# A change to a kernel

A Trainium2 kernel in raw Bass. Each change is traced through the code before it is run; then its result is given, and at the end why.

## The inputs

From the reference program:

~~~python
D_MODEL = 2048
BATCH = 1
SEQ = 256
DEPTH = 1
ALPHA = (2.0 * DEPTH) ** 0.25
BETA = (8.0 * DEPTH) ** -0.25
LN_EPS = 1e-5
RMS_EPS = 1e-5
SSD_D_INNER = 2 * D_MODEL
SSD_HEAD_DIM = 64
SSD_N_HEADS = SSD_D_INNER // SSD_HEAD_DIM
SSD_N_GROUPS = 8
SSD_HEADS_PER_GROUP = SSD_N_HEADS // SSD_N_GROUPS
SSD_D_STATE = 128
SSD_CONV_W = 4
SSD_CONV_DIM = SSD_D_INNER + 2 * SSD_N_GROUPS * SSD_D_STATE
SSD_CHUNK = 128
GLA_N_HEADS = 4
GLA_D_KEY = D_MODEL // 2
GLA_D_VALUE = D_MODEL
GLA_HEAD_K = GLA_D_KEY // GLA_N_HEADS
GLA_HEAD_V = GLA_D_VALUE // GLA_N_HEADS
GLA_GATE_RANK = 16
GLA_GATE_NORMALIZER = 16.0
GLA_CHUNK = 64
D_FF = 4 * D_MODEL
IN_SPLIT_SIZES = (SSD_D_INNER, SSD_CONV_DIM, SSD_N_HEADS, GLA_D_KEY, GLA_D_KEY, GLA_D_VALUE, GLA_D_VALUE, GLA_GATE_RANK, D_MODEL, D_MODEL)
D_IN_PROJ = SSD_D_INNER + SSD_CONV_DIM + SSD_N_HEADS + 2 * GLA_D_KEY + 2 * GLA_D_VALUE + GLA_GATE_RANK + 2 * D_MODEL
_first_inputs = first_inputs
DEPTH_2 = 2
GRID_W = 64
def setup_inputs(seed=0):
    out = dict(first_inputs(seed))
    for name, value in second_inputs(seed + 1).items():
        if name != "x":
            out[name + "_2"] = value
    return out
def setup_inputs(seed=0):
    import zlib
    import numpy as np
    out = dict(_drawn_inputs(seed))
    spreads = {}
    factors = {'norm_pre_2': 4.485,
     'norm_post_2': 6.879,
     'a_q_norm_2': 8.0,
     'a_k_norm_2': 8.0,
     'b_q_norm_2': 8.0,
     'b_kv_norm_2': 8.0,
     'c_rpb_2': 8.0}
    for name, (base, spread) in spreads.items():
        noise = np.random.default_rng([zlib.crc32(name.encode()), seed]).standard_normal(out[name].shape)
        drawn = base * np.exp(spread * noise) if base else spread * noise
        out[name] = __import__('jax').numpy.asarray(drawn.astype(out[name].dtype))
    for name, factor in factors.items():
        out[name] = (out[name] * factor).astype(out[name].dtype)
    return out
~~~

## The kernel

This version passes the check below. Parts that the changes do not touch are left out, as marked.

~~~python
from contextlib import ExitStack
import numpy as np
import concourse.bass as bass
import concourse.mybir as mybir
F32 = mybir.dt.float32
F32R = mybir.dt.float32r
ALU = mybir.AluOpType
ACT = mybir.ActivationFunctionType
AX = mybir.AxisListType.X
P = 128
S = 256
NT = S // P
D = 2048
KT = D // P
# ... lines 15 to 22 stand in the diff
SSD_FIRST, SSD_PACE = 54, 26
GLA_PACE = 26
LOWER_FIRST = 8
SSD_IN = 2 * D
SSD_G, SSD_HG, SSD_P, SSD_N = 8, 8, 64, 128
SSD_H = SSD_G * SSD_HG
SQUARE = 32
CONV_W = 4
CONV_T = 2
TAP_RING = 2
WARM, FILL = 10, 3
FINE = 4
GLA_H, GLA_K, GLA_V, GLA_C, GLA_R = 4, 256, 512, 64, 16
FF = 4 * D
ALPHA = 2.0 ** 0.25
COL_Z = 0
COL_XBC = SSD_IN
COL_BC = COL_XBC + SSD_IN
COL_DT = COL_XBC + SSD_IN + 2 * SSD_G * SSD_N
COL_Q = COL_DT + SSD_H
COL_K = COL_Q + GLA_H * GLA_K
COL_V = COL_K + GLA_H * GLA_K
COL_G = COL_V + D
COL_GK = COL_G + D
COL_GATE = COL_GK + GLA_R
N_IN = COL_GATE + 2 * D
LAYERS = 2
HD = 128
A_H, A_KV, B_H, C_H = 8, 2, 4, 4
B_QL, B_KVL, B_ROPE = 512, 256, 64
GRID = 64
ROWS = S // GRID
WIN_R, WIN_C = 8, 16
UNIT_H = 4
UW = UNIT_H * HD
# ... lines 58 to 114 left out
class Block:
    def __init__(self, number, first, weight, x0, kts, n, kind, info, every):
# ... lines 117 to 119 left out
        self.pieces = max(1, kts // QK)
        self.per = min(QK, kts)
        self.last = first + self.pieces - 1
        self.order, self.tiles = list(range(self.pieces)), None
        self.before, self.ends, self.flush = [], False, False
        self.halved, self.own, self.turns = {}, None, {}
    def tile(self, q, k):
        n = self.order[q] * QK + k
# ... lines 128 to 186 left out
def tokens(t):
    return slice(t * P, (t + 1) * P)
# ... lines 189 to 192 left out
def weight_at(w, col, n):
    w = w.rearrange("(k p) n -> p k n", p=P)
    kts = min(QK, w.shape[1])
    return lambda q: [w[:, q * kts:(q + 1) * kts, col:col + n]]
def schedule(i):
# ... lines 198 to 224 left out
    into(COL_BC).before = [("start",)]
# ... lines 226 to 248 left out
    b.order = b.order[KT // QK:] + b.order[:KT // QK]
# ... lines 250 to 262 left out
    for f in range(FF // D):
        for j in range(NB):
            b = block(weight_at(i["w_up"][0], f * D + j * BLK, BLK), 0, KT, BLK, "hidden", f, j)
            if j < NB - 1:
                beside(b, "hidden", f, j, at=2 * KT // QK - 1)
# ... lines 268 to 276 left out
    for l in range(LAYERS):
# ... lines 278 to 298 left out
        up_q(LAT_Q, 0, HD)
        into2(C2_AG + UW)
        up_q(LAT_QR, HD, B_ROPE)
        for col in (C2_BG, C2_Q, C2_K, C2_V, C2_G):
            into2(col)
        sides.append((begin + 2 * KT // QK + DRAIN, "latents", (l,)))
        units = [("grouped", l, 0), ("grouped", l, 1), ("latent_unit", l), ("neighbour", l)]
        for n, (name, *info) in enumerate(units):
            sides.append((begin + UNIT_FIRST + n * UNIT_PACE, name, tuple(info)))
        first = A_H + B_H
        for j in range(NB):
            b = block(weight_at(i["w_out_2"][l][:first * P], j * BLK, BLK), KT, first, BLK, "sum",
                      ("heads", l), j, False, every=1)
        b.ends = True
        for j in range(NB):
            b = block(weight_at(i["w_out_2"][l][first * P:], j * BLK, BLK), KT + first, KT - first, BLK, "sum",
                      ("rest", l), j, True)
            if j == 0:
                beside(b, "post_begins", l, at=0)
        edge_of(2 + l, blocks[-2:])
    blocks[-1].ends = True
    sides.sort(key=lambda one: one[0])
    return blocks, sides
def emit(nc, ctx, values, i, out):
    tallies = []
    def tally(name, step=1):
        tallies.append(Tally(nc, ctx, name, values, step))
        return tallies[-1]
    def stage(name, engines="pe act dve"):
        made = Stage(nc, ctx, name, values, engines)
        tallies.extend(made.all)
        return made
    def sb(name, shape, dt=F32):
        return ctx.enter_context(nc.sbuf_tensor(name, shape, dt))
    def turned_scratch(name, n):
# ... lines 334 to 342 stand in the diff
    arena = sb("arena", [P, 14080])
    ident = sb("ident", [P, P])
    columns = sb("columns", [P, LAYERS, KT])
    bank = [ctx.enter_context(nc.psum_tensor(f"bank{b}", [P, BLK], F32)) for b in range(8)]
    class Room:
        def __init__(self, at=0):
            self.at = at
        def __call__(self, *shape):
            n = int(np.prod(shape))
            a = arena[:, self.at:self.at + n]
            self.at += n
            assert self.at <= arena.shape[1], self.at
            if len(shape) == 2:
                a = a.rearrange("p (a b) -> p a b", a=shape[0])
            if len(shape) == 3:
                a = a.rearrange("p (a b c) -> p a b c", a=shape[0], b=shape[1])
            return a
    before_proj = scratch("proj", [CONV_W - 1 + S, N_IN])
    dram = {
        "proj": before_proj[CONV_W - 1:, :],
        "shared": scratch("shared", [SSD_H + GLA_R, S]),
        "proj2": scratch("proj2", [S, N_IN2]),
        "latent": scratch("latent", [S, 2048]),
    }
    proj, proj2 = rows(dram["proj"]), rows(dram["proj2"])
    gated = rows(scratch("gated", [S, D]))
    heads_y = turned_scratch("heads_y", SSD_G - SSD_UPPER)
    heads_o = turned_scratch("heads_o", GLA_H)
    hidden_by_feature = [turned_scratch(f"hidden{f}", NB - 1) for f in range(FF // D)]
    by_feature = {("proj", COL_BC + j * BLK): None for j in range(2 * SSD_G * SSD_N // BLK)}
    by_feature.update({("proj", COL_Q + j * BLK): None for j in range(2 * GLA_H * GLA_K // BLK)})
    by_feature.update({("proj2", col): None for col in (C2_Q, C2_K)})
    by_feature.update({("latent", col): None for col in (LAT_Q, LAT_K)})
    by_feature = {at: turned_scratch(f"{at[0]}_{at[1]}", 1)[0] for at in by_feature}
    skew = scratch("skew", [C_H * DR, GRID, P])
# ... lines 378 to 384 stand in the diff
    drain_act = tally("drain_act")
    drain_dve = tally("drain_dve")
    stored = [tally(f"stored{n}", 16) for n in range(2)]
    branch_out = [tally(f"branch{n}_out", 16) for n in range(2)]
    load = [tally(f"load{n}", 16) for n in range(4)]
    half_in = [tally(f"half{n}_in", 16) for n in range(2)]
    gate_in = tally("gate_in", 16)
    hidden_out = [tally(f"hidden{n}_out", 16) for n in range(2)]
    hidden_in = [tally(f"hidden{n}_in", 16) for n in range(2)]
    total_in = tally("total_in", 16)
    columns_in = tally("columns_in", 16)
    bias_in = tally("bias_in", 16)
# ... lines 397 to 402 stand in the diff
    taps_in = [tally(f"taps{n}_in", 16) for n in range(TAP_RING)]
    mix_in = [tally(f"mix{n}_in", 16) for n in range(2)]
    other_in = tally("other_in", 16)
    side_out = tally("side_out", 16)
    out_done = tally("out_done", 16)
    result_out = tally("result_out", 16)
    start = stage("start", "act dve")
    shared = stage("shared", "pe act dve pool")
    ssd = stage("ssd")
    turned = stage("turned")
    gla = stage("gla")
    merge = stage("merge")
    total_up = stage("total", "act dve")
    edge = stage("edge")
    tail = tally("tail")
    hidden = stage("hidden", "pe act dve")
    unit = stage("unit")
    post = stage("post", "act dve")
    def both_landed(b):
        return [sent_off(c) for n in range(2) for c in [last_store(b, n)] if c is not None]
    def sent_off(c):
        return (branch_out if c.kind == "ssd_branch" else stored)[c.half][c.number]
    def last_store(b, half):
        done = [c for c in blocks[:b.number + 1] if c.half == half and c.kind in ("dram", "shared_in", "ssd_branch")]
        return done[-1] if done else None
    def store_before(b):
        return last_store(blocks[b.number - 1], b.half) if b.number else None
    def drained_by(b):
        if b.kind == "shared_in":
            return drain_act[b.number]
        return drain_dve[b.number] if b.own is None else edge.dve["sum", b.own, b.info[1], NT - 1]
    start_of = {}
    for b in blocks:
        start_of.setdefault((b.kind, *b.info), b)
    room = Room()
    xin = room(KT, S)
# ... lines 439 to 523 left out
            self.edge = room(P)
            self.parts = ((self.cq, self.gq, B_QL, 4), (self.ckv, self.gkv, B_KVL, 2))
    class LatentUnit:
        def __init__(self):
            room = Room(work2)
            self.q, self.k = room(B_H, S), room(B_H, S)
            self.qr, self.v = room(NT, B_H * B_ROPE), room(NT, B_H * HD)
            self.cos, self.sin = room(NT, B_ROPE), room(NT, B_ROPE)
            self.qt, self.kt, self.pt = room(B_H, S), room(B_H, S), room(UNIT_H, S)
            self.qpe, self.kpe = room(B_H // 2, S), room(1, S)
            self.pairs, self.twice = room(NT, B_H // 2, P), room(NT, P)
            self.tmp = room(B_H, B_ROPE)
            self.gate = room(NT, UW)
            self.probs = [four(self.q), four(self.qt)]
    class Neighbour:
        def __init__(self):
            room = Room(work2)
            self.q, self.k, self.v, self.gate = room(C_H, S), room(C_H, S), room(NT, UW), room(NT, UW)
            self.qt, self.kt, self.pt = room(C_H, S), room(C_H, S), room(UNIT_H, S)
            self.bias, self.mask = room(NT, C_H * S), room(NT, S)
            self.probs = [four(self.q), four(self.k)]
    ga, la, lu, nu = Grouped(), Latents(), LatentUnit(), Neighbour()
    def tensor():
        pe = nc.tensor
        def turn(b, source, n=4):
            for k in range(n):
                op = pe.transpose(bank[b][:, k * P:(k + 1) * P], source[:, k * P:(k + 1) * P], ident[:, :])
            return op
        def zeros(n):
            for _ in range(n):
                pe.matmul(bank[7][:, 0:P], drained[:, 1, 0, 0:P], drained[:, 1, 0, 0:P], start=True, stop=True)
        def at_start():
            pe.wait_ge(*start.dve["zeros"])
            zeros(WARM)
            pe.wait_ge(*start.dve["lo", 0])
# ... lines 559 to 573 stand in the diff
            pe.wait_ge(*ident_in[()])
            pe.wait_ge(*drain_act[start_of["shared_in",].number])
            for t in range(NT):
                op = pe.transpose(bank[6][:, t * SSD_H:(t + 1) * SSD_H], drained[0:SSD_H, 1, 0, tokens(t)],
                                  ident[0:SSD_H, 0:SSD_H])
            pe.wait_ge(*columns_in[LAYERS - 1])
            n = LAYERS * KT
            op = pe.transpose(bank[6][:, P:P + n], drained[0:n, 1, 1, 0:P], ident[0:n, 0:n])
            op.then_inc(*shared.pe("dt"))
            yield 13
            pe.wait_ge(*shared.dve["aa"])
            pe.wait_ge(*load[0]["shared"])
            n2 = NT * SSD_H
            pe.matmul(bank[4][:, 0:n2], tri, flat(tab[:, AA:AA + 2, :]), start=True, stop=True)
            pe.wait_ge(*shared.pool["ones"])
            pe.matmul(bank[5][:, 0:n2], ones, flat(tab[:, AA:AA + 2, :]), start=True, stop=True).then_inc(
                *shared.pe("cs"))
            yield 16
            pe.wait_ge(*shared.dve["cs"])
            pe.transpose(bank[6][:, 0:P], flat(tab[:, CS:CS + 2, :]), ident[:, :]).then_inc(*shared.pe("cst"))
        def ssd_group(g):
            yield SSD_STEP["cb"]
            pe.wait_ge(*ssd.act["conv", g, 1])
            if g == 0:
                pe.wait_ge(*shared.act["cst"])
            else:
                pe.wait_ge(*ssd.dve["both", g - 1])
            for t in range(NT):
                pe.matmul(bank[4][:, tokens(t)], cv[:, 0, tokens(t)], cv[:, 1, tokens(t)], start=True, stop=True)
            pe.matmul(bank[4][:, S:S + P], cv[:, 0, 0:P], cv[:, 1, P:2 * P], start=True, stop=True).then_inc(
                *ssd.pe("cb", g))
            yield SSD_STEP["y"]
            pe.wait_ge(*ssd.dve["xw", g])
            for t in range(NT):
                for h in range(SSD_HG):
# ... lines 609 to 622 left out
        def gla_head(h):
# ... lines 624 to 630 left out
            for t in range(NT):
                op = pe.matmul(bank[4][:, t * GLA_K:(t + 1) * GLA_K], lowt[0:GLA_R + 1, tokens(t)],
# ... lines 633 to 669 left out
        def turn_chunk(n, m):
            c, t = CHUNKS[m]
            if m >= 4:
                pe.wait_ge(*(edge.act["ht", n, m - 4] if n else edge.dve["lo", n, m - 4]))
# ... lines 674 to 690 left out
        def attend(key, at, q_of, k_of, value, probs, pt, gate, rotated=None):
# ... lines 692 to 696 left out
            for t in range(NT):
                for hh in range(UNIT_H):
                    op = pe.matmul(scores(t, hh), q_of(hh)[:, tokens(t)], k_of(hh),
# ... lines 700 to 702 left out
            for t in range(NT if rotated else 0):
                qpe, kpe = rotated
                for hh in (0, 2, 1, 3):
                    half = slice(hh // 2 * B_ROPE, (hh // 2 + 1) * B_ROPE)
                    op = pe.matmul(scores(t, hh), qpe[half, hh % 2, tokens(t)], kpe[half, 0, :], start=False,
# ... lines 708 to 765 left out
        def result(b):
            if b.kind == "gla_branch":
                j = b.info[0]
                for t in range(NT):
                    if j:
                        pe.wait_ge(*merge.dve["lo", j - 1, t])
                    pe.wait_ge(*merge.dve["merged", j, t])
                    turn(6 + t, merged[:, b.half, t, :]).then_inc(*merge.pe("turned", j, t))
            if b.kind == "hidden" and b.info[1] == NB - 1:
                f, j = b.info
                for t in range(NT):
                    pe.wait_ge(*(hidden.dve["lo", f - 1, j, t] if f else edge.dve["lo", 0, 4 + t]))
                    pe.wait_ge(*drain_dve[b.number])
                    turn(4 + t, hid[:, b.half, t, :]).then_inc(*hidden.pe("turned", f, j, t))
        def factor_ready(b, q, ts):
            k = q * QK // 4
            if b.number == 0 and q:
                pe.wait_ge(*start.dve["lo", q])
            begins = b.halved.get(0, ("", 0, 0))
            if begins[0] == "begin" and q % 2 == 0:
                pe.wait_ge(*edge.dve["lo", begins[1], CHUNKS.index((k, ts[-1]))])
            if b.kind == "sum" and b.info[1] == 0 and q % 2 == 0:
                what = b.info[0]
                if what[0] == "mix":
                    pe.wait_ge(*merge.dve["lo", k, 1])
                if what[0] == "down":
                    pe.wait_ge(*hidden.dve["lo", what[1], k, 1])
                if what[0] == "heads":
                    pe.wait_ge(*unit.dve["out_lo", what[1], *(("a", 0), ("a", 1), ("b", 0))[k], 1])
                if what[0] == "rest":
                    pe.wait_ge(*unit.dve["out_lo", what[1], "c", 0, 1])
            if b.kind == "ssd_branch" and b.info[0] == 0:
                k = 2 * b.order[q]
                if k < KT and k % 4 == 0:
                    pe.wait_ge(*ssd.dve["lo", k // 4, NT - 1])
                if k >= KT and k % 4 == 0:
                    pe.wait_ge(*turned.dve["lo", 2 * (k - KT) // 4 + 1])
            if b.kind == "gla_branch" and b.info[0] == 0 and q % 2 == 0:
                pe.wait_ge(*merge.dve["o_lo", 2 * k + 1])
            if b.kind == "dram" and b.info[0] == "latent" and b.info[1] in (LAT_Q, LAT_K) and q == 0:
                pe.wait_ge(*unit.dve["latent_lo", b.info[2], 1 if b.info[1] == LAT_K else 0, 1])
        def stream():
# ... lines 808 to 814 stand in the diff
                if q == 0 and ts[0] == 0:
                    for name, *info in b.before:
                        for _ in stages[name](*info):
                            pass
                    if b.number >= 2:
                        pe.wait_ge(*drained_by(blocks[b.number - 2]))
                if b.kind == "shared_in":
                    shared_columns(b, q)
                    beside.reach(p, b.every)
                    continue
                factor_ready(b, q, ts)
                if ts[0] == 0 and p >= FINE:
                    pe.wait_ge(*split_lo[p])
                for k in range(b.per):
                    xk = b.tile(q, k)
                    for t in ts:
                        if p < FINE:
# ... lines 832 to 840 stand in the diff
                    continue
                op.then_inc(*summed(p))
                if p == 0:
                    zeros(FILL)
                if b.number and q == b.drain_at and not (blocks[b.number - 1].flush or blocks[b.number - 1].own is not None):
                    result(blocks[b.number - 1])
                beside.reach(p, b.every)
                if q == b.pieces - 1:
                    if b.ends:
                        beside.finish()
                    if b.flush:
                        result(b)
        stream()
    def scalar():
        act = nc.scalar
# ... lines 856 to 869 stand in the diff
            return A(x_hi[:, x0:x0 + n, tokens(t)], full, ACT.Copy)
        def all_stored(b):
            for s in both_landed(b):
                act.wait_ge(*s)
        def root_of(st, key, ap):
            act.wait_ge(*st.dve[("recip", *key)])
            A(ap, ap, ACT.Sqrt).then_inc(*st.act("root", *key))
        def log1p_exp(st, key, to, e, u):
            act.wait_ge(*st.dve[("abs", *key)])
            A(e, e, ACT.Exp, scale=-1.0).then_inc(*st.act("exp", *key))
            act.wait_ge(*st.dve[("u", *key)])
            A(to, u, ACT.Ln).then_inc(*st.act("ln", *key))
        def at_start():
            for p in range(AHEAD):
                split_input(p)
                if p >= FINE:
                    convert(p)
                    continue
                act.wait_ge(*first_in[p][()])
                A(w_hi[:, p, 0, :], raw[:, p, 0, :], ACT.Copy).then_inc(*start.act("w_hi", p))
                act.wait_ge(*second_in[p][()])
                A(w_hi[:, p, 1, :], raw[:, p, 1, :], ACT.Copy).then_inc(*split_hi(p))
            act.dma_start(ident[:, :], i["identity"]).then_inc(*ident_in())
            yield
        def ssd_shared():
            yield 2
            act.wait_ge(*start.dve["lo", KT // QK - 1])
            act.dma_start(tri, i["causal"]).then_inc(*load[0]("tri"))
            act.dma_start(dt_bias, row_of(i["ssd_dt_bias"][0], SSD_H)).then_inc(*load[0]("dt_bias"))
            act.dma_start(alog, row_of(i["ssd_A_log"][0], SSD_H)).then_inc(*load[0]("alog"))
            act.dma_start(tab[:, DD, :], row_of(i["ssd_D"][0], SSD_H)).then_inc(*load[0]("shared"))
            yield 9
            log1p_exp(shared, (), flat(tab[:, DT:DT + 2, :]), flat(t_b), flat(t_c))
            act.wait_ge(*load[0]["shared"])
            A(alog, alog, ACT.Exp).then_inc(*shared.act("a"))
# ... lines 905 to 911 left out
            A(flat(t_b), bank[6][:, 0:P], ACT.Copy).then_inc(*shared.act("cst"))
            act.wait_ge(*shared.act.now)
            act.dma_start(decays, flat(t_b)).then_inc(*side_out("decays"))
        def ssd_group(g):
# ... lines 916 to 930 left out
            def taps(w):
                slot = w % TAP_RING
                act.dma_start(tap_u[:, slot, :, :], rows(before_proj[w:w + S, :])[
                    :, :, COL_XBC + g * CH:COL_XBC + (g + 1) * CH]).then_inc(*taps_in[slot](g, w))
                act.dma_start(tap_w[:, slot, :], row_of(i["taps"][g, w], CH)).then_inc(*taps_in[slot](g, w))
# ... lines 936 to 942 left out
            for c in range(CONV_T):
                A(cv[:, c, :], ut[:, c, 0:S], ACT.Copy, scale=cw[:, c, 0:1]).then_inc(*ssd.act("first", g, c))
# ... lines 945 to 966 left out
            A(cross, bank[4][:, S:S + P], ACT.Copy).then_inc(*ssd.act("cross", g))
# ... lines 968 to 987 left out
            if g < SSD_UPPER:
                for t in range(NT):
                    act.wait_ge(*ssd.pe["out", g, t])
                    high(5 + t, KT + 4 * g, t).then_inc(*ssd.act("hi", g, t))
# ... lines 992 to 994 left out
        def turned_lower():
# ... lines 996 to 1004 left out
            for n in range(4):
                for t in range(NT):
# ... lines 1007 to 1009 left out
                    if t == 0:
                        act.wait_ge(*summed[end - KT // QK + 2 * n + 1])
                    high(7, 4 * n, t).then_inc(*turned.act("hi", m))
# ... lines 1013 to 1029 left out
        def gla_head(h):
# ... lines 1031 to 1062 left out
            A(att[0:GLA_C, 0:NT, GLA_C:P], bank[4][0:GLA_C, 0:S].rearrange("p (t n) -> p t n", t=NT)[:, :, GLA_C:P],
              ACT.Copy).then_inc(*gla.act("inner", h))
            A(att[:, NT, :], bank[4][:, 2 * P:3 * P], ACT.Copy).then_inc(*gla.act("cross", h))
# ... lines 1066 to 1079 left out
        def turn_heads_o():
# ... lines 1081 to 1086 left out
            for n in range(NB):
                for t in range(NT):
# ... lines 1089 to 1091 left out
                    act.wait_ge(*summed[begin + 2 * n + 1])
# ... lines 1093 to 1108 left out
        def sum_begins(n):
# ... lines 1110 to 1120 left out
            else:
                act.wait_ge(*edge.pe["turned", 0, 7])
                act.wait_ge(*edge.dve["y", 0, 7])
                act.wait_ge(*edge.dve["lo", 0, 7])
            for t in range(NT):
                yield
                A(total[:, t, :], total[:, t, :], ACT.Copy, scale=ALPHA).then_inc(*total_up.act("scaled", n, t))
# ... lines 1128 to 1137 left out
        def edge_stage(n):
# ... lines 1139 to 1143 left out
            def take(m):
                c, t = CHUNKS[m]
                act.wait_ge(*edge.pe["turned", n, m])
                if n == 0:
                    high(4 + m % 4, 4 * c, t).then_inc(*edge.act("hi", n, m))
                    return
                ht = hts[n - 1][:, m % HT_RING, :]
                if m >= HT_RING:
                    act.wait_ge(*edge.dve["lo", n, m - HT_RING])
                for k in range(4):
                    part = slice(k * P, (k + 1) * P)
                    op = A(ht[:, part], bank[4 + m % 4][:, part], ACT.Copy,
# ... lines 1156 to 1158 left out
                A(x_hi[:, 4 * c:4 * c + 4, tokens(t)], ht.rearrange("p (k n) -> p k n", k=4), ACT.Copy).then_inc(
                    *edge.act("hi", n, m))
# ... lines 1161 to 1234 left out
        def out_of_banks(key, to, banks, width):
            heads = to.shape[1]
            act.wait_ge(*unit.pe[key])
            for h in range(0, heads, 2):
                n = min(2, heads - h)
                A(to[0:width, h:h + n, :], bank[banks[h // 2]][0:width, 0:n * S].rearrange("p (h n) -> p h n", h=n),
                  ACT.Copy).then_inc(*unit.act(*((key[0] + "t",) if key[0] in "qk" else (key[0],)), *key[1:]))
        def attend(key, at, probs, pt, scale, of_bias, gate, gate_col, x0):
# ... lines 1243 to 1251 left out
            def take_probs(t):
                act.wait_ge(*unit.pe["turned_probs", *key, t])
                for n in range(2):
                    A(pt[:, 2 * n:2 * n + 2, :], bank[4 + n][:, :].rearrange("p (h n) -> p h n", h=2),
                      ACT.Copy).then_inc(*unit.act("pt", *key, t))
# ... lines 1257 to 1334 left out
        def hidden_turned(f, j):
# ... lines 1336 to 1341 left out
            if j == 0:
                act.wait_ge(*summed[start_of["hidden", f, 0].first - 1])
            for t in range(NT):
                act.wait_ge(*hidden.dve["turned", f, j, t])
                high(6 + t, KT + 4 * j, t).then_inc(*hidden.act("hi", f, j, t))
# ... lines 1347 to 1355 left out
        def result(b):
            before = store_before(b)
            if b.kind == "shared_in":
                act.wait_ge(*summed[b.last])
                act.wait_ge(*zeros_out[CONV_W - 2])
                A(drained[0:b.n, b.half, 0, 0:S], bank[2 * b.half][0:b.n, 0:S], ACT.Copy).then_inc(
                    *drain_act(b.number))
            if b.kind == "dram":
                act.wait_ge(*summed[b.last])
# ... lines 1365 to 1368 left out
                A(drained[:, b.half, 0, 0:b.n], bank[2 * b.half][:, 0:b.n], ACT.Copy, **scaled(b)).then_inc(
                    *drain_act(b.number))
            if b.kind == "latent_in":
                n, l = b.info
                act.wait_ge(*summed[b.last])
                x, _, w, _ = la.parts[n]
                if n:
                    A(kr[:, 0, :], bank[2 * b.half][:, w:b.n], ACT.Copy, **scaled(b))
                A(x[:, 0, :], bank[2 * b.half][:, 0:w], ACT.Copy, **scaled(b)).then_inc(*drain_act(b.number))
# ... lines 1378 to 1380 left out
            if b.kind == "gla_branch":
                j = b.info[0]
                sigmoid(m_gate, 1, j)
                for t in range(NT):
                    act.wait_ge(*merge.pe["turned", j, t])
                    if j == 0 and t == 0:
                        act.wait_ge(*summed[start_of["gla_branch", 0].first - 1])
                    high(6 + t, KT + 4 * j, t).then_inc(*merge.act("hi", j, t))
                if j + 1 < NB:
                    others(j + 1)
            if b.kind == "hidden" and b.info[1] == NB - 1:
                f, j = b.info
                for t in range(NT):
                    act.wait_ge(*hidden.pe["turned", f, j, t])
                    high(4 + t, KT + 4 * j, t).then_inc(*hidden.act("hi", f, j, t))
# ... lines 1396 to 1408 left out
                    *branch_out[b.half](b.number))
                if h + 1 < NB:
                    gate_of(s_gate, s_grow, h + 1, 0)
        def stream():
            beside = Beside(stages, sides)
            for b in blocks:
                for name, *info in b.before:
                    for _ in stages[name](*info):
                        pass
                for q in range(b.pieces):
                    p = b.first + q
                    if b.number == 0 and q + AHEAD < b.pieces:
                        split_input(q + AHEAD)
                    if p + AHEAD < len(places):
                        convert(p + AHEAD)
                    if b.kind == "sum" and b.info[0][0] == "rest" and b.info[1] == 2 + q:
                        squares_of(blocks[b.number - 2])
                    if b.number and q == b.drain_at and not (blocks[b.number - 1].flush or blocks[b.number - 1].own is not None):
                        result(blocks[b.number - 1])
                    if b.number and q == b.store_at and not (blocks[b.number - 1].flush or blocks[b.number - 1].own is not None):
                        store(blocks[b.number - 1])
                    beside.reach(p, b.every)
                if b.ends:
                    beside.finish()
                if b.flush:
                    result(b)
                    store(b)
        stream()
        act.wait_ge(*out_done.now)
        for t in branch_out + [side_out]:
            act.wait_ge(*t.now)
    def vector():
        dve = nc.vector
        TT, STT, TS = dve.tensor_tensor, dve.scalar_tensor_tensor, dve.tensor_scalar
# ... lines 1443 to 1450 stand in the diff
            TT(x_lo[:, pair, :], xin[:, pair, :], x_hi[:, pair, :].bitcast(F32), ALU.subtract).then_inc(
                *start.dve("lo", p))
        def lower(b, x0, t, n=4):
            full = bank[b][:, 0:n * P].rearrange("p (k n) -> p k n", k=n)
            return TT(x_lo[:, x0:x0 + n, tokens(t)], full, x_hi[:, x0:x0 + n, tokens(t)].bitcast(F32), ALU.subtract)
        def turn(to, source):
            return dve.transpose(to, source)
        def root_of(st, key, to, sums, n, eps):
            TS(to, sums, 1.0 / n, eps, ALU.mult, ALU.add).then_inc(*st.dve("mean", *key))
            dve.wait_ge(*st.dve.now)
            dve.reciprocal(to, to).then_inc(*st.dve("recip", *key))
        def log1p_exp(st, key, to, x, e, u):
            STT(e, x, -1.0, x, ALU.mult, ALU.max).then_inc(*st.dve("abs", *key))
            dve.wait_ge(*st.act[("exp", *key)])
            TS(u, e, 1.0, None, ALU.add).then_inc(*st.dve("u", *key))
            dve.wait_ge(*st.dve.now)
            STT(e, u, -1.0, e, ALU.add, ALU.subtract).then_inc(*st.dve("e", *key))
            dve.wait_ge(*st.dve.now)
            dve.wait_ge(*st.act[("ln", *key)])
            dve.reciprocal(u, u).then_inc(*st.dve("ru", *key))
            dve.wait_ge(*st.dve.now)
            TT(e, e, u, ALU.mult).then_inc(*st.dve("eu", *key))
            dve.wait_ge(*st.dve.now)
            TT(to, to, e, ALU.subtract).then_inc(*st.dve("log", *key))
            dve.wait_ge(*st.dve.now)
        def at_start():
            dve.memset(drained[:, 1, 0, 0:P], 0.0).then_inc(*start.dve("zeros"))
            for p in range(AHEAD):
                split_input(p)
                if p >= FINE:
                    convert(p)
                    continue
                dve.wait_ge(*start.act["w_hi", p])
                TT(w_lo[:, p, 0, :], raw[:, p, 0, :], w_hi[:, p, 0, :].bitcast(F32), ALU.subtract).then_inc(
                    *start.dve("w_lo", p))
                dve.wait_ge(*split_hi[p])
                TT(w_lo[:, p, 1, :], raw[:, p, 1, :], w_hi[:, p, 1, :].bitcast(F32), ALU.subtract).then_inc(
                    *split_lo(p))
            yield
        def ssd_shared():
# ... lines 1491 to 1509 left out
            TT(alog, bank[5][:, 0:SSD_H], tab[:, CS, :], ALU.subtract).then_inc(*shared.dve("left"))
            dve.wait_ge(*shared.act["left"])
            TT(tab[:, DW, :], tab[:, DT, :], alog, ALU.mult).then_inc(*shared.dve("dw"))
        def ssd_group(g):
# ... lines 1514 to 1532 left out
            def tap(w):
                slot = w % TAP_RING
                u, by = tap_u[:, slot, :, :], wide(tap_w[:, slot, :].unsqueeze(1), [P, NT, CH])
                dve.wait_ge(*taps_in[slot][g, w])
# ... lines 1537 to 1622 left out
            if g < SSD_UPPER:
                yield SSD_STEP["out"]
                for t in range(NT):
                    dve.wait_ge(*ssd.act["hi", g, t])
                    lower(5 + t, KT + 4 * g, t).then_inc(*ssd.dve("lo", g, t))
        def turned_lower():
            for n in range(4):
                for t in range(NT):
# ... lines 1631 to 1633 left out
                    if m:
                        dve.wait_ge(*turned.dve["lo", m - 1])
                    turn(by_tile(bank[7]), halves[n % 2][:, :, tokens(t)]).then_inc(*turned.dve("turned", m))
                    yield LOWER_FIRST + 3 * n + t
                    dve.wait_ge(*turned.act["hi", m])
                    lower(7, 4 * n, t).then_inc(*turned.dve("lo", m))
# ... lines 1640 to 1646 left out
        def gla_head(h):
# ... lines 1648 to 1655 left out
            dve.tensor_copy(flat(e1), x).then_inc(*gla.dve("raw", h))
# ... lines 1657 to 1661 left out
            STT(flat(e2), flat(e3), -1.0, flat(e2), ALU.add, ALU.subtract).then_inc(*gla.dve("rest", h))
# ... lines 1663 to 1667 left out
            TT(flat(gk), flat(gk), flat(e2), ALU.subtract).then_inc(*gla.dve("log", h))
            dve.wait_ge(*gla.dve.now)
            STT(flat(gk), x, 0.0, flat(gk), ALU.min, ALU.subtract).then_inc(*gla.dve("gk", h))
# ... lines 1671 to 1727 left out
        def turn_heads_o():
            for n in range(NB):
                for t in range(NT):
# ... lines 1731 to 1738 left out
                    turn(by_tile(bank[4 + k % 4]), o_in[:, n, :, tokens(t)]).then_inc(*merge.dve("o_turned", k))
# ... lines 1740 to 1746 left out
        def edge_stage(n):
            ends = [b for b in blocks if b.own == n]
            def taken(b, t):
                j = b.info[1]
                dve.wait_ge(*(summed[b.last] if t else tail[b.number]))
# ... lines 1752 to 1772 left out
            def chunk(m):
# ... lines 1774 to 1777 left out
                if n < 2:
                    dve.wait_ge(*load[1]["ln", n])
                    STT(some, some, mean_var[:, t, 0:1], ln_g[:, cols], ALU.subtract, ALU.mult).then_inc(
# ... lines 1781 to 1788 left out
            def low(m):
                c, t = CHUNKS[m]
                dve.wait_ge(*edge.act["hi", n, m])
                if n == 0:
                    lower(4 + m % 4, 4 * c, t).then_inc(*edge.dve("lo", n, m))
                    return
                part = x_lo[:, 4 * c:4 * c + 4, tokens(t)]
                TT(part, hts[n - 1][:, m % HT_RING, :].rearrange("p (k n) -> p k n", k=4),
                   x_hi[:, 4 * c:4 * c + 4, tokens(t)].bitcast(F32), ALU.subtract).then_inc(*edge.dve("lo", n, m))
# ... lines 1798 to 1903 left out
        def rope(x, heads, n, cos, sin, tmp, done, to=None, into=lambda a: a):
# ... lines 1905 to 2043 left out
        def hidden_turned(f, j):
# ... lines 2045 to 2047 left out
            for t in range(NT):
                if f or j:
                    dve.wait_ge(*hidden.dve["lo", *((f, j - 1) if j else (f - 1, NB - 2)), t])
                else:
                    dve.wait_ge(*edge.dve["lo", 0, 6 + t])
                turn(by_tile(bank[6 + t]), hid_in[half][:, :, tokens(t)]).then_inc(*hidden.dve("turned", f, j, t))
            yield 3
            for t in range(NT):
                dve.wait_ge(*hidden.act["hi", f, j, t])
                lower(6 + t, KT + 4 * j, t).then_inc(*hidden.dve("lo", f, j, t))
# ... lines 2058 to 2068 left out
        def result(b):
            before = store_before(b)
            dve.wait_ge(*summed[b.last])
# ... lines 2072 to 2095 left out
            if b.kind == "gla_branch":
# ... lines 2097 to 2109 left out
                for t in range(NT):
                    dve.wait_ge(*merge.act["hi", j, t])
                    lower(6 + t, KT + 4 * j, t).then_inc(*merge.dve("lo", j, t))
            if b.kind == "hidden":
# ... lines 2114 to 2124 left out
                for t in range(NT if j == NB - 1 else 0):
                    dve.wait_ge(*hidden.act["hi", f, j, t])
                    lower(4 + t, KT + 4 * j, t).then_inc(*hidden.dve("lo", f, j, t))
# ... lines 2128 to 2171 left out
    def gpsimd():
# ... lines 2173 to 2180 left out
        pool.wait_ge(*start.dve["lo", KT // QK - 1])
# ... lines 2182 to 2198 left out
            pool.wait_ge(*side_out["skew", l])
            pool.dma_start(nu.mask, rows(i["window"])).then_inc(*bias_in(l))
            for r in range(ROWS):
                half = slice((r % 2) * GRID, (r % 2 + 1) * GRID)
                for hh in range(C_H):
                    pool.dma_start(nu.bias[half, r // 2, hh * S:(hh + 1) * S].rearrange("p (a b) -> p a b", a=ROWS),
                                   bass.AP(skew.tensor, (hh * DR + ROWS - 1 - r) * GRID * P + GRID - 1,
                                           [[P - 1, GRID], [GRID * P, ROWS], [1, GRID]])).then_inc(*bias_in(l))
        def residual(l):
            pool.wait_ge(*unit.pe["turned_out", l, "c", 0, NT - 1])
            pool.wait_ge(*unit.dve["out_lo", l, "c", 0, NT - 1])
            pool.wait_ge(*out_done[l, NT - 1])
            first = start_of["sum", ("rest", l), 0, True].first
            for at, j, weights in RESIDUAL[l]:
                pool.wait_ge(*summed[first + at])
                cols = slice(j * BLK, (j + 1) * BLK)
                if weights:
                    pool.dma_start(post_g[:, cols], row_of(i["norm_post_2"][l][cols], BLK)).then_inc(*post_in[j](l))
                else:
                    pool.dma_start(xr[:, :, cols], rows(out[0])[:, :, cols]).then_inc(*xr_in[j](l))
        sent = [b for b in blocks if b.kind == "dram"]
        sends([b for b in blocks if b.kind == "shared_in" or b.kind == "dram" and b.info[0] == "proj"])
        for b in blocks:
            if b.kind == "hidden" and b.info[1] < NB - 1:
                f, j = b.info
                pool.wait_ge(*drain_dve[b.number])
                turned_store(pool.dma_start, hidden_by_feature[f][j], hid[:, b.half, :, :],
                             lambda: hidden_out[j % 2](f, j))
        for l in range(LAYERS):
            sends([b for b in sent if b.info[0] in ("proj2", "latent") and b.info[-1] == l])
            biases(l)
            residual(l)
        for t in stored:
            pool.wait_ge(*t.now)
# ... lines 2233 to 2244 stand in the diff
                    sp.dma_start(raw[:, p, 0, :], part[:, 0, :]).then_inc(*first_in[p]())
                    sp.dma_start(raw[:, p, 1, :], part[:, 1, :]).then_inc(*second_in[p]())
                    continue
                width = part.shape[-1]
                sp.dma_start(raw[:, slot, 0:b.per, col:col + width], part).then_inc(*landed[slot](p))
                col += width
        for m in RESULT:
            c, t = CHUNKS[m]
            cols = slice(c * BLK, (c + 1) * BLK)
            sp.wait_ge(*edge.dve["y", 1 + LAYERS, m])
            sp.dma_start(rows(out[0])[:, t, cols], total[:, t, cols]).then_inc(*result_out(m))
        sp.wait_ge(*result_out.now)
    sync()
    tensor()
    scalar()
    vector()
    gpsimd()
    return {t.name: t.values for t in tallies}
def constants():
    j, t = np.arange(P)[:, None], np.arange(P)[None, :]
    same = (j // GLA_C) == (t // GLA_C)
    most = np.where((j % GLA_C) <= np.arange(GLA_C)[None, :], np.finfo(np.float32).max, 0.0)
    c = {"most64": most, "least64": -most, "identity": j == t, "causal": j <= t, "causal64": ((j <= t) & same) / 16.0}
    tok = np.arange(S)
    for n, name in ((HD, "128"), (B_ROPE, "64")):
        half = n // 2
        freq = (np.float32(1.0) / (np.float32(10000.0) ** (np.arange(0, half, 2, dtype=np.float32)
                                                           / np.float32(half)))).astype(np.float32)
        parts_c, parts_s = [], []
        for pos in (tok // GRID, tok % GRID):
            ang = pos.astype(np.float32)[:, None] * freq[None, :]
            parts_c += [np.cos(ang), np.cos(ang)]
            parts_s += [-np.sin(ang), np.sin(ang)]
        c["cos" + name], c["sin" + name] = np.concatenate(parts_c, 1), np.concatenate(parts_s, 1)
# ... lines 2279 to 2298 left out
def kernel(**inputs):
# ... lines 2300 to 2303 left out
    arrays["x_t"] = feature_layout(np.asarray(inputs["x"])[0])
# ... lines 2305 to 2312 left out
~~~

## The check

Each version is built for the chip and then run in the instruction-level simulator with its race detector on. The run must end, and the outputs must be finite and agree with the reference within bounds. A version can fail by a data race, a semaphore race, a deadlock, NaN or inf, wrong values, a read of memory that it has not written, or a refusal by the build. The simulator fills memory that was never written with NaN and refuses most reads of bytes that still belong to an earlier tile.

## Change 1, to the kernel above

~~~diff
--- before.py
+++ after.py
@@ -15,8 +15,8 @@
 QK = 2
 BLK = 512
 NB = D // BLK
-RAW_RING = 4
-SPLIT_RING = 8
+HI_RING = 8
+LO_RING = 12
 AHEAD = 4
 DRAIN, STORE = 3, 5
 LEAD = 6
@@ -334,9 +334,10 @@
         return scratch(name, [n, BLK // SQUARE, SQUARE, S // SQUARE, SQUARE])
     def scratch(name, shape):
         return nc.dram_tensor(name, shape, F32, kind="Internal").ap()
-    raw = sb("raw", [P, RAW_RING, QK, BLK])
-    w_hi = sb("w_hi", [P, SPLIT_RING, QK, BLK], F32R)
-    w_lo = sb("w_lo", [P, SPLIT_RING, QK, BLK], F32R)
+    w_hi = sb("w_hi", [P, HI_RING, QK, BLK], F32R)
+    lo_at = nc.sbuf_base
+    w_lo = sb("w_lo", [P, LO_RING, QK, BLK], F32R)
+    raw = nc.alloc_sbuf_tensor_at("raw", [P, LO_RING, QK, BLK], F32, offset=lo_at)
     x_hi = sb("x_hi", [P, 2 * KT, S], F32R)
     x_lo = sb("x_lo", [P, 2 * KT, S], F32R)
     drained = sb("stage", [P, 2, NT, BLK])
@@ -378,7 +379,7 @@
     decays = scratch("decays", [NT * SSD_H, P])
     blocks, sides = schedule(i)
     places = [(b, q) for b in blocks for q in range(b.pieces)]
-    landed = [tally(f"raw{n}_landed", 16) for n in range(RAW_RING)]
+    landed = [tally(f"raw{n}_landed", 16) for n in range(LO_RING)]
     split_hi = tally("split_hi")
     split_lo = tally("split_lo")
     summed = tally("summed")
@@ -397,6 +398,7 @@
     post_in = [tally(f"post{j}_in", 16) for j in range(NB)]
     xr_in = [tally(f"xr{j}_in", 16) for j in range(NB)]
     ident_in = tally("ident_in", 16)
+    x_in = [tally(f"x{p}_in", 16) for p in range(KT // QK)]
     first_in = [tally(f"first{p}_in", 16) for p in range(FINE)]
     second_in = [tally(f"second{p}_in", 16) for p in range(FINE)]
     zeros_out = tally("zeros_out", 16)
@@ -559,15 +561,15 @@
             yield
         def shared_columns(b, q):
             p = b.first + q
-            r = p % SPLIT_RING
+            hi, lo = p % HI_RING, p % LO_RING
             pe.wait_ge(*split_lo[p])
             o = bank[2 * b.half][0:b.n, 0:S]
             for k in range(b.per):
                 xk = b.tile(q, k)
                 a, z_ = q == 0 and k == 0, q == b.pieces - 1 and k == b.per - 1
-                pe.matmul(o, w_lo[:, r, k, 0:b.n], x_hi[:, xk, :], start=a, stop=False)
-                pe.matmul(o, w_hi[:, r, k, 0:b.n], x_hi[:, xk, :], start=False, stop=False)
-                op = pe.matmul(o, w_hi[:, r, k, 0:b.n], x_lo[:, xk, :], start=False, stop=z_)
+                pe.matmul(o, w_lo[:, lo, k, 0:b.n], x_hi[:, xk, :], start=a, stop=False)
+                pe.matmul(o, w_hi[:, hi, k, 0:b.n], x_hi[:, xk, :], start=False, stop=False)
+                op = pe.matmul(o, w_hi[:, hi, k, 0:b.n], x_lo[:, xk, :], start=False, stop=z_)
             op.then_inc(*summed(p))
         def ssd_shared():
             yield 5
@@ -808,7 +810,7 @@
             beside = Beside(stages, sides)
             for b, q, ts in in_turn(blocks):
                 p = b.first + q
-                r = p % SPLIT_RING
+                hi, lo = p % HI_RING, p % LO_RING
                 turned_now = b.turns.get((q, ts[0] if len(ts) == 1 else None))
                 if turned_now:
                     turn_chunk(*turned_now)
@@ -832,9 +834,9 @@
                             pe.wait_ge(*(split_lo[p] if k else start.dve["w_lo", p]))
                         a, z_ = q == 0 and k == 0, q == b.pieces - 1 and k == b.per - 1
                         o = bank[2 * b.half + t][:, 0:b.n]
-                        pe.matmul(o, x_hi[:, xk, tokens(t)], w_lo[:, r, k, 0:b.n], start=a, stop=False)
-                        pe.matmul(o, x_hi[:, xk, tokens(t)], w_hi[:, r, k, 0:b.n], start=False, stop=False)
-                        op = pe.matmul(o, x_lo[:, xk, tokens(t)], w_hi[:, r, k, 0:b.n], start=False, stop=z_)
+                        pe.matmul(o, x_hi[:, xk, tokens(t)], w_lo[:, lo, k, 0:b.n], start=a, stop=False)
+                        pe.matmul(o, x_hi[:, xk, tokens(t)], w_hi[:, hi, k, 0:b.n], start=False, stop=False)
+                        op = pe.matmul(o, x_lo[:, xk, tokens(t)], w_hi[:, hi, k, 0:b.n], start=False, stop=z_)
                 if ts[-1] == 0:
                     if q == b.pieces - 1:
                         op.then_inc(*tail(b.number))
@@ -856,14 +858,14 @@
         A = act.activation
         def convert(p):
             b, q = places[p]
-            act.wait_ge(*landed[p % RAW_RING][p])
-            if p >= SPLIT_RING:
-                act.wait_ge(*summed[p - SPLIT_RING])
-            A(w_hi[:, p % SPLIT_RING, 0:b.per, 0:b.n], raw[:, p % RAW_RING, 0:b.per, 0:b.n], ACT.Copy).then_inc(
+            act.wait_ge(*landed[p % LO_RING][p])
+            if p >= HI_RING:
+                act.wait_ge(*summed[p - HI_RING])
+            A(w_hi[:, p % HI_RING, 0:b.per, 0:b.n], raw[:, p % LO_RING, 0:b.per, 0:b.n], ACT.Copy).then_inc(
                 *split_hi(p))
         def split_input(p):
             pair = slice(p * QK, (p + 1) * QK)
-            act.wait_ge(*load[p % 4]["x", p])
+            act.wait_ge(*x_in[p][()])
             A(x_hi[:, pair, :], xin[:, pair, :], ACT.Copy).then_inc(*start.act("hi", p))
         def high(b, x0, t, n=4):
             full = bank[b][:, 0:n * P].rearrange("p (k n) -> p k n", k=n)
@@ -1443,8 +1445,8 @@
         def convert(p):
             b, q = places[p]
             dve.wait_ge(*split_hi[p])
-            TT(w_lo[:, p % SPLIT_RING, 0:b.per, 0:b.n], raw[:, p % RAW_RING, 0:b.per, 0:b.n],
-               w_hi[:, p % SPLIT_RING, 0:b.per, 0:b.n].bitcast(F32), ALU.subtract).then_inc(*split_lo(p))
+            TT(w_lo[:, p % LO_RING, 0:b.per, 0:b.n], raw[:, p % LO_RING, 0:b.per, 0:b.n],
+               w_hi[:, p % HI_RING, 0:b.per, 0:b.n].bitcast(F32), ALU.subtract).then_inc(*split_lo(p))
         def split_input(p):
             pair = slice(p * QK, (p + 1) * QK)
             dve.wait_ge(*start.act["hi", p])
@@ -2233,12 +2235,12 @@
     def sync():
         sp = nc.sync
         for p, (b, q) in enumerate(places):
-            slot = p % RAW_RING
-            if p >= RAW_RING:
-                sp.wait_ge(*split_lo[p - RAW_RING])
+            slot = p % LO_RING
+            if p >= LO_RING:
+                sp.wait_ge(*summed[p - LO_RING])
             if b.number == 0:
                 pair = slice(q * QK, (q + 1) * QK)
-                sp.dma_start(xin[:, pair, :], i["x_t"][:, pair, :]).then_inc(*load[q % 4]("x", q))
+                sp.dma_start(xin[:, pair, :], i["x_t"][:, pair, :]).then_inc(*x_in[q]())
             col = 0
             for part in b.weight(b.order[q]):
                 if p < FINE:
~~~

### Trace

**Step 1. The diff by hunk.**
- Constants: `RAW_RING` 4 and `SPLIT_RING` 8 become `HI_RING` 8 and `LO_RING` 12.
- Buffers: `w_hi` keeps 8 slots. `w_lo` grows to 12. `raw` grows to 12 slots and is placed at `lo_at`, read just before `w_lo` is allocated.
- `landed`: 4 tallies become 12. New `x_in`: 8 tallies.
- `shared_columns` and the PE stream: `r` splits into `hi` and `lo`.
- ACT `convert` and `split_input`: new moduli, and the input wait moves to `x_in`.
- DVE `convert`: new moduli.
- SP: slot is `p % 12`, the wait is `summed[p - 12]` instead of `split_lo[p - 4]`, and the input DMAs increment `x_in`.

**Step 2. Space.** Does the layout still fit? One slot is 2·512·4 = 4096 bytes per partition. Before: `raw` 16384 + `w_hi` 32768 + `w_lo` 32768 = 81920. After: `w_hi` 32768 + `w_lo` 49152 = 81920. With `x_hi` and `x_lo` 65536, `stage` 8192, `arena` 56320, `ident` 512 and `columns` 128, the sum is 212608. The Trainium skill's SBUF page gives about 208 KiB usable, about 212,800 bytes, so about 200 remain, as before. `raw` ends where `w_lo` ends, 49152 after `lo_at`, so even a base raised to the end of `raw` would not move.

**Step 3. Do `raw` and `w_lo` coincide?** `lo_at = nc.sbuf_base` comes directly before `w_lo`. The size before it is a multiple of 4096, so alignment padding is unlikely. Both have shape `[P, 12, 2, 512]` with 4-byte elements, hence slot s, k, column c is one address in both. The builder's treatment of a tensor placed over a live one is not printed; the explicit offset form is the only evidence that overlap is accepted.

**Step 4. In-place subtraction.** Does DVE destroy bytes before they are used? `TT(w_lo[:, p % LO_RING, 0:b.per, 0:b.n], raw[:, p % LO_RING, ...], w_hi[:, p % HI_RING, ...]...)` has output equal to input 0 element for element. There is no shifted overlap, and `tensor_tensor` has no 2-port mode, so each element is read before its own result is written. All operands start at partition 0. The other reader of `raw`, ACT, has finished: `dve.wait_ge(*split_hi[p])`, incremented by the ACT copy itself.

**Step 5. The fine pieces, p = 0 to 3.** Could the k = 0 subtraction disturb k = 1? ACT copies `raw[:, 0, 0, :]` after `first_in[0]`, and DVE overwrites only those 2048 bytes after `start.act["w_hi", 0]`. The second DMA and ACT's second copy touch the next 2048 bytes. DVE touches these after `split_hi[0]`. PE reads k = 0 after `start.dve["w_lo", 0]` and k = 1 after `split_lo[0]`. The plain slot index `p` in these lines equals p % 12 and p % 8 for p < 4. The halves stay disjoint.

**Step 6. First reuse of a low slot, p = 12.** Who last used slot 0? DMA wrote it, ACT read it, DVE overwrote it, and PE reads `w_lo[:, 0]` until piece 0 is complete. SP now has `sp.wait_ge(*summed[p - LO_RING])`, that is `summed[0]`. The matmul increments it on completion, and PE matmuls complete in program order. PE had waited `split_lo[0]`, DVE `split_hi[0]`, ACT the landing. One wait thus covers all four earlier accesses. The old `split_lo` wait would not have protected the PE read, but it is gone.

**Step 7. High slots.** Piece 8 uses high slot 0 and low slot 8. ACT waits `summed[0]` before writing `w_hi[:, 0]`, and PE uses `hi = 0`, `lo = 8`. For p = 20: high slot 4, last used by 12; low slot 8, last used by 8. ACT waits `summed[12]`; SP waited `summed[8]`. Every printed use in ACT, DVE and PE has the matching modulus.

**Step 8. Blocks taken one token tile at a time.** Does a first pass with `ts == (0,)` release a slot too early? The stream skips `summed` there: `if ts[-1] == 0:` gives at most `tail` and then `continue`. Only the t = 1 visit executes `op.then_inc(*summed(p))`. The slot therefore stays held until both tiles have read it. The body of `in_turn` is left out, but the release sits after the second tile.

**Step 9. Can the later SP wait form a cycle?** `convert(p)` on ACT needs the landing of p, which needs `summed[p - 12]`. The same `convert(p)` already waits for `summed[p - 8]`. The new need is weaker, since p − 12 is an earlier piece. During consecutive first-tile visits, the high ring of 8 remains the tight one, unchanged. For p = 0 to 11 SP does not wait at all. Between weight DMAs SP has no other wait, so no cycle arises.

**Step 10. Landing semaphores.** Can two transfers in flight mix on one count? Pieces p and p + 12 share a tally. The second is issued after `summed[p]`, which implies ACT passed `landed[p]` with its full count. A piece made of several parts waits for the value after its last increment. Slots 0 to 3 are first counted at p = 12 to 15, because p < 4 uses `first_in` and `second_in`; the lookup is by key, so the start at zero is consistent.

**Step 11. Input transfers.** `x_in[q]()` pairs with `x_in[p][()]`, as `ident_in()` does with `ident_in[()]`. Block 0 has 16 // 2 = 8 pieces, q = 0 to 7, and eight tallies exist. ACT calls `split_input` for 0 to 3 and then q + 4 up to 7. All eight transfers go out without a wait, into `xin`, each with its own semaphore. The old form, with two x transfers on `load[0]` no longer spaced by the split wait, would have been ambiguous; this one is not. Does `load[0]` still work? `tri`, `dt_bias`, `alog` and `shared` now count from zero, and the printed wait is for `shared`, the last of them. Any unprinted wait for `load[...]["x", ...]` cannot be judged.

**Step 12. Semaphore count.** Sixteen tallies are added. The printed list then comes to about 101, with stages expanded per engine, below the 256 per core.

**Step 13. The tail.** The last weight DMA waits for the `summed` of twelve pieces before, which ACT also waits past. SP then waits for `edge.dve["y", ...]` before the results, as before. Every piece counted on `landed` is consumed by a `convert`.

**Step 14. Operand legality.** PE reads `w_lo` as F32R, written by DVE under that name. The DMA writes plain F32 under `raw`, and ACT and DVE read it as F32. PE never reads the raw bytes, because `split_lo[p]` stands before its first use.

**Step 15. Weighing.** No ordering fault appears. The riskiest access is the weight DMA into bytes PE reads as `w_lo`, closed by `sp.wait_ge(*summed[p - LO_RING])`. What remains is the builder's acceptance of the overlapping placement and any unprinted user of the old names. The forecast is a pass.

Verdict before the run: it passes the check (chance of passing: 88 in 100).

### Result

The version passed the check. It also gave the right result on a Trainium2 chip.

## Why change 1 passed

A near version failed with a semaphore race:

~~~text
SemaphoreRace: SP (I-62) increments semaphore 121:load0 from 16 to 32 and is not ordered after Activation (I-16324)'s wait for it >= 16, which can be met by SP (I-50) (incremented it to 16) and also by this update: on hardware the wait may pass after either.
~~~

From that version to this one:

~~~diff
--- before.py
+++ after.py
@@ -399,4 +399,5 @@
     xr_in = [tally(f"xr{j}_in", 16) for j in range(NB)]
     ident_in = tally("ident_in", 16)
+    x_in = [tally(f"x{p}_in", 16) for p in range(KT // QK)]
     first_in = [tally(f"first{p}_in", 16) for p in range(FINE)]
     second_in = [tally(f"second{p}_in", 16) for p in range(FINE)]
@@ -865,5 +866,5 @@
         def split_input(p):
             pair = slice(p * QK, (p + 1) * QK)
-            act.wait_ge(*load[p % 4]["x", p])
+            act.wait_ge(*x_in[p][()])
             A(x_hi[:, pair, :], xin[:, pair, :], ACT.Copy).then_inc(*start.act("hi", p))
         def high(b, x0, t, n=4):
@@ -2240,5 +2241,5 @@
             if b.number == 0:
                 pair = slice(q * QK, (q + 1) * QK)
-                sp.dma_start(xin[:, pair, :], i["x_t"][:, pair, :]).then_inc(*load[q % 4]("x", q))
+                sp.dma_start(xin[:, pair, :], i["x_t"][:, pair, :]).then_inc(*x_in[q]())
             col = 0
             for part in b.weight(b.order[q]):
~~~

The bytes most at risk are the low ring, where `raw` and `w_lo` share addresses. Piece 12's DMA lands in slot 0, which PE read as piece 0's low part. `sp.wait_ge(*summed[p - LO_RING])` holds it back, and the matmul that increments `summed` completes after all earlier ones.

That wait also lets SP issue pieces 0 to 11 without stopping. In the kernel before, the input transfer for q = 4 came after `sp.wait_ge(*split_lo[p - RAW_RING])`. `split_lo[0]` follows `split_hi[0]`, and ACT reaches that only after `split_input(0)` has waited for its input. So `load[0]` passed from 16 to 32 only after the wait for 16.

The near version kept `load[q % 4]("x", q)` without that spacing. Its message names SP I-62 raising `load0` from 16 to 32, unordered with an Activation wait for at least 16 that I-50 was meant to meet. These are likely the q = 4 and q = 0 transfers and `split_input(0)`. The deciding rule is the message's: an update that the wait did not count must be ordered after the wait or after the updates that it counted. The Trainium skill's DMA page gives the chip's reason: partial completions of two DMAs in flight can together fill one count.

`x_in[q]()` with `x_in[p][()]` gives each of the eight transfers its own semaphore.

The trace in hindsight. The forecast was right. Step 11 decided it: eight unspaced input transfers, eight tallies, and the old shared `load[0]` named as ambiguous, which the near run confirms. Step 6 closed the slot reuse. Recounted: 81920 bytes for the rings before and after, 212608 in all, about 200 to spare, 16 tallies added, 101 in the printed list. One reason is false: step 14 puts `split_lo[p]` before PE's first use of every piece, but for p < 4 the k = 0 half is read after `start.dve["w_lo", p]`, as step 5 says; its conclusion that PE never reads the raw bytes still holds. Step 3 guessed that the builder accepts the overlapping placement and adds no padding; step 8 rested on the unprinted `in_turn`; step 11 left open unprinted waits on `load[...]["x", ...]`. The pass shows that the placement is accepted and that none of these broke the run; the correct result on the chip agrees.

To carry over. When a ring is deepened and its producer's wait moves later or away, list every other DMA issued in that loop: two that shared a semaphore may have been kept apart only by the old wait, and each then needs its own, unless the wait is for the value after both increments, or the later increment is still ordered after the wait on the earlier one or after the increments which that wait counted.
